# First full version of the two-layer trunk: looped five-engine kernel with split float32r matmuls, windowed sink attention, pooling and gated FFN

A Trainium2 kernel in raw Bass, reviewed for correctness before it was run.

## The reference

~~~python
import math
import jax, jax.numpy as jnp
from jax import lax
import numpy as np
D_MODEL = 1024
BATCH = 1
SEQ = 512
DEPTH = 2
CHUNK = 64
HEAD_DIM = 64
ATTN_WIDTH = D_MODEL // 2
N_Q_HEADS = ATTN_WIDTH // HEAD_DIM
N_KV_HEADS = 2
GQA_GROUP = N_Q_HEADS // N_KV_HEADS
WINDOW = 128
WINDOW_CHUNKS = WINDOW // CHUNK
POOL_WIDTH = D_MODEL - ATTN_WIDTH
POOL_WINDOWS = (2, 4, 8, 16)
N_POOL_GROUPS = len(POOL_WINDOWS)
POOL_GROUP_WIDTH = POOL_WIDTH // N_POOL_GROUPS
NUM_BUCKETS = 32
MAX_DISTANCE = 128
D_FF = (8 * D_MODEL + 3 * 256 - 1) // (3 * 256) * 256
IN_WIDTH = N_Q_HEADS * HEAD_DIM + 2 * N_KV_HEADS * HEAD_DIM + POOL_WIDTH
EPS = 1e-6
NEG = -1e30
kernel_name = "hybrid_swa_sink_pool_trunk"
def _rmsnorm(x, g):
    xf = x.astype(jnp.float32)
    y = xf * lax.rsqrt(jnp.mean(xf * xf, axis=-1, keepdims=True) + EPS)
    return (y * g.astype(jnp.float32)).astype(x.dtype)
def _t5_bucket(rel):
    half = NUM_BUCKETS // 2
    ret = jnp.where(rel > 0, half, 0)
    n = jnp.abs(rel)
    max_exact = half // 2
    n_safe = jnp.maximum(n, 1).astype(jnp.float32)
    large = max_exact + (jnp.log(n_safe / max_exact) / math.log(MAX_DISTANCE / max_exact)
                         * (half - max_exact)).astype(jnp.int32)
    large = jnp.minimum(large, half - 1)
    return ret + jnp.where(n < max_exact, n, large)
def _band_bias(rel_bias):
    qi = jnp.arange(CHUNK, dtype=jnp.int32)[:, None]
    kn = jnp.arange(WINDOW, dtype=jnp.int32)[None, :]
    rel = kn - (WINDOW_CHUNKS - 1) * CHUNK - qi
    b = rel_bias.astype(jnp.float32)[_t5_bucket(rel)]
    return jnp.transpose(b, (2, 0, 1)).reshape(N_KV_HEADS, GQA_GROUP, CHUNK, WINDOW)
def _window_sink_attention(q, k, v, sink, bias):
    b, s, _ = q.shape
    nc = s // CHUNK
    q = q.reshape(b, nc, CHUNK, N_KV_HEADS, GQA_GROUP, HEAD_DIM)
    k = k.reshape(b, nc, CHUNK, N_KV_HEADS, HEAD_DIM)
    v = v.reshape(b, nc, CHUNK, N_KV_HEADS, HEAD_DIM)
    def band(t):
        parts = [jnp.pad(t, ((0, 0), (j, 0), (0, 0), (0, 0), (0, 0)))[:, :nc]
                 for j in range(WINDOW_CHUNKS - 1, -1, -1)]
        return jnp.concatenate(parts, axis=2)
    kb, vb = band(k), band(v)
    sc = jnp.einsum('bcqkgd,bcnkd->bkgcqn', q, kb).astype(jnp.float32) * (HEAD_DIM ** -0.5)
    sc = sc + bias[None, :, :, None]
    key_chunk = (jnp.arange(nc)[:, None] - (WINDOW_CHUNKS - 1)
                 + jnp.arange(WINDOW)[None, :] // CHUNK)
    valid = (key_chunk >= 0)[:, None, :]
    sc = jnp.where(valid, sc, NEG)
    sk = sink.astype(jnp.float32).reshape(N_KV_HEADS, GQA_GROUP)[None, :, :, None, None, None]
    m = jnp.maximum(jnp.max(sc, axis=-1, keepdims=True), sk)
    p = jnp.exp(sc - m)
    probs = p / (jnp.sum(p, axis=-1, keepdims=True) + jnp.exp(sk - m))
    o = jnp.einsum('bkgcqn,bcnkd->bcqkgd', probs.astype(v.dtype), vb)
    return o.reshape(b, s, ATTN_WIDTH)
def _multiscale_pool(p, w_pool, scale):
    b, s, _ = p.shape
    pg = p.reshape(b, s, N_POOL_GROUPS, POOL_GROUP_WIDTH)
    pf = pg.astype(jnp.float32)
    cs = jnp.cumsum(pf, axis=1)
    t = jnp.arange(1, s + 1, dtype=jnp.float32)
    means = []
    for g, w in enumerate(POOL_WINDOWS):
        c = cs[:, :, g]
        lag = jnp.pad(c, ((0, 0), (w, 0), (0, 0)))[:, :s]
        cnt = jnp.minimum(t, float(w))[None, :, None]
        means.append((c - lag) / cnt)
    d = (jnp.stack(means, axis=2) - pf).astype(p.dtype)
    y = jnp.einsum('bsgc,gce->bsge', d, w_pool)
    return y.reshape(b, s, POOL_WIDTH) * scale
def setup_inputs(seed: int = 0) -> dict:
    key = jax.random.key(seed)
    ks = jax.random.split(key, 14)
    f = jnp.float32
    nrm = lambda k, shape, s: jax.random.normal(k, shape, f) * s
    return {
        "x": nrm(ks[0], (BATCH, SEQ, D_MODEL), 1.0),
        "w_in": nrm(ks[1], (DEPTH, D_MODEL, IN_WIDTH), D_MODEL ** -0.5),
        "w_o": nrm(ks[2], (DEPTH, D_MODEL, D_MODEL), D_MODEL ** -0.5),
        "attn_sink": nrm(ks[3], (DEPTH, N_Q_HEADS), 0.5),
        "rel_bias": nrm(ks[4], (NUM_BUCKETS, N_Q_HEADS), 0.5),
        "pool_w": nrm(ks[5], (DEPTH, N_POOL_GROUPS, POOL_GROUP_WIDTH, POOL_GROUP_WIDTH), POOL_GROUP_WIDTH ** -0.5),
        "pool_scale": 1.0 + nrm(ks[6], (DEPTH, POOL_WIDTH), 0.05),
        "norm_mix": 1.0 + nrm(ks[7], (DEPTH, D_MODEL), 0.05),
        "norm_ffn": 1.0 + nrm(ks[8], (DEPTH, D_MODEL), 0.05),
        "w_gate": nrm(ks[9], (DEPTH, D_MODEL, D_FF), D_MODEL ** -0.5),
        "w_up": nrm(ks[10], (DEPTH, D_MODEL, D_FF), D_MODEL ** -0.5),
        "w_down": nrm(ks[11], (DEPTH, D_FF, D_MODEL), D_FF ** -0.5),
        "norm_final": 1.0 + nrm(ks[12], (D_MODEL,), 0.05),
    }
def reference(x, w_in, w_o, attn_sink, rel_bias, pool_w, pool_scale, norm_mix, norm_ffn,
              w_gate, w_up, w_down, norm_final):
    bias = _band_bias(rel_bias)
    nq = N_Q_HEADS * HEAD_DIM
    nkv = N_KV_HEADS * HEAD_DIM
    for l in range(DEPTH):
        h = _rmsnorm(x, norm_mix[l])
        z = h @ w_in[l]
        q = z[..., :nq]
        k = z[..., nq:nq + nkv]
        v = z[..., nq + nkv:nq + 2 * nkv]
        p = z[..., nq + 2 * nkv:]
        a = _window_sink_attention(q, k, v, attn_sink[l], bias)
        m = _multiscale_pool(p, pool_w[l], pool_scale[l])
        x = x + jnp.concatenate([a, m], axis=-1) @ w_o[l]
        h = _rmsnorm(x, norm_ffn[l])
        x = x + (jax.nn.silu(h @ w_gate[l]) * (h @ w_up[l])) @ w_down[l]
    return _rmsnorm(x, norm_final)
_drawn_inputs = setup_inputs
def setup_inputs(seed=0):
    import zlib
    import numpy as np
    out = dict(_drawn_inputs(seed))
    spreads = {}
    factors = {'attn_sink': 8.0}
    for name, (base, spread) in spreads.items():
        noise = np.random.default_rng([zlib.crc32(name.encode()), seed]).standard_normal(out[name].shape)
        drawn = base * np.exp(spread * noise) if base else spread * noise
        out[name] = __import__('jax').numpy.asarray(drawn.astype(out[name].dtype))
    for name, factor in factors.items():
        out[name] = (out[name] * factor).astype(out[name].dtype)
    return out
~~~

## The kernel

A first version; none has passed the check yet.

The kernel runs both layers in one launch, keeping the residual stream transposed in SBUF and streaming 128-column weight units through two slots. Each operand of the large matmuls is split into a float32r high part and a remainder, and three products are accumulated to recover near-fp32 accuracy. Attention, pooling and the last four input-projection units are interleaved on the five engines. Hand-written monotone semaphores with absolute counts let hardware loops replace unrolled code.

~~~python
from contextlib import ExitStack
import numpy as np
import concourse.bass as bass
from concourse import mybir
F32 = mybir.dt.float32
F32R = mybir.dt.float32r
ALU = mybir.AluOpType
ACT = mybir.ActivationFunctionType
AX_X = mybir.AxisListType.X
P = 128
S = 512
D = 1024
L = 2
KT = D // P
CH = 64
NC = S // CH
HD = 64
NQ = 8
WIN = 128
NB = 32
POOL_W = (2, 4, 8, 16)
NG = len(POOL_W)
PAD = 16
FF = 2816
FT = FF // P
FH = FT // 2
IN_W = 1280
EPS = 1e-6
NEG = -1e30
REL = CH + WIN - 1
NT = NQ // 2
U_IN, U_O, U_GU, U_DN = IN_W // P, KT, FT, KT
U_FFN = U_GU + U_DN
UL = U_IN + U_O + 2 * U_FFN
FREE = 2
def bucket_table():
    rel = np.arange(REL) - (WIN - 1)
    half, exact = NB // 2, NB // 4
    n = np.abs(rel)
    large = exact + (np.log(np.maximum(n, 1).astype(np.float32) / np.float32(exact))
                     / np.float32(np.log(128 / exact)) * np.float32(half - exact)).astype(np.int32)
    b = np.where(rel > 0, half, 0) + np.where(n < exact, n, np.minimum(large, half - 1))
    return (np.arange(NB)[:, None] == b[None, :]).astype(np.float32)
def pool_counts():
    t = np.arange(1, PAD + 1, dtype=np.float32)
    return (np.float32(1) / np.minimum(t[None, :], np.array(POOL_W, np.float32)[:, None])).astype(np.float32)
def build(nc, x, w_in, w_o, attn_sink, rel_bias, pool_w, pool_scale, norm_mix, norm_ffn,
          w_gate, w_up, w_down, norm_final, onehot, inv_counts, identity, out):
    ctx = ExitStack()
    with ctx:
        def sb(name, shape, dt=F32):
            return ctx.enter_context(nc.sbuf_tensor(name, shape, dt))
        def sem(name):
            return ctx.enter_context(nc.semaphore(name))
        ctx.enter_context(nc.allow_non_contiguous_dma(reason="small parameters, once"))
        xT = sb("xT", [P, KT, S])
        x_hi = sb("x_hi", [P, KT, S], F32R)
        x_lo = sb("x_lo", [P, KT, S], F32R)
        a_hi = sb("a_hi", [P, FH, S], F32R)
        a_lo = sb("a_lo", [P, FH, S], F32R)
        raw = sb("raw", [P, 2, FH * P])
        w_hi = sb("w_hi", [P, 2, FH * P], F32R)
        w_lo = sb("w_lo", [P, 2, FH * P], F32R)
        square = sb("square", [P, 2, S])
        square_sum = sb("square_sum", [P, S])
        rms = sb("rms", [P, S])
        rstd = sb("rstd", [P, S])
        work = sb("work", [P, S // P * D])
        x_tok = work[:, :].rearrange("p (t d) -> p t d", d=D)
        qT = work[:, 0:NT * S].rearrange("p (c t q) -> p c t q", t=NT, q=CH)
        score = work[:, NT * S:(NT + 2) * S].rearrange("p (c j k) -> p c j k", j=NT, k=WIN)
        prob = work[:, (NT + 2) * S:(NT + 4) * S].rearrange("p (c j k) -> p c j k", j=NT, k=WIN)
        kT = sb("kT", [P, CH + S])
        vT = sb("vT", [P, CH + S])
        v_band = sb("v_band", [P, NC, P])
        bias = sb("bias", [P, NT, WIN])
        bias_first = sb("bias_first", [P, NT, WIN])
        probT = sb("probT", [P, 2, S])
        neg_max = sb("neg_max", [P, NC, NT])
        row_max = sb("row_max", [P, NC, NT])
        sink_arg = sb("sink_arg", [P, NC, NT])
        sink_exp = sb("sink_exp", [P, NC, NT])
        row_sum = sb("row_sum", [P, NC, NT])
        denom = sb("denom", [P, NC, NT])
        inv_denom = sb("inv_denom", [P, NC, NT])
        pool_in = sb("pool_in", [P, PAD + S])
        win_a = sb("win_a", [P, PAD + S])
        win_b = sb("win_b", [P, PAD + S])
        head_mean = sb("head_mean", [P, PAD])
        pool_d = sb("pool_d", [P, S])
        gate = sb("gate", [P, S])
        sig = sb("sig", [P, S])
        silu = sb("silu", [P, S])
        silu_r = sb("silu_r", [P, S])
        act = sb("act", [P, S])
        ones = sb("ones", [P, P])
        ident = sb("ident", [P, P])
        eps = sb("eps", [P, 1])
        onehot_sb = sb("onehot_sb", [NB, REL])
        rel_sb = sb("rel_sb", [NB, NQ])
        rel_cols = sb("rel_cols", [NB, NQ, CH])
        bias_rows = sb("bias_rows", [P, NT, REL])
        inv_cnt = sb("inv_cnt", [P, NG, PAD])
        gains = sb("gains", [P, (2 * L + 1) * KT])
        pool_w_sb = sb("pool_w_sb", [P, L, NG, P])
        scales = sb("scales", [P, L * NG])
        sinks = sb("sinks", [P, L, NQ])
        sink_rows = sb("sink_rows", [P, L, NT])
        neg_sink = sb("neg_sink", [P, L, NT])
        pool_wl = sb("pool_wl", [P, NG, P])
        bias_dram = nc.dram_tensor("bias_scratch", (P * NT * REL,), F32)
        def bank(name):
            return ctx.enter_context(nc.psum_tensor(name, [P, S], F32))
        acc = [bank("acc0"), bank("acc1")]
        ps_norm = bank("ps_norm")
        ps_pair = ctx.enter_context(nc.psum_tensor("ps_pair", [P, 2, S], F32))
        ps_score = [ps_pair[:, 0, :], ps_pair[:, 1, :]]
        ps_probT = bank("ps_probT")
        ps_o = bank("ps_o")
        ps_pool = bank("ps_pool")
        x_loaded = sem("x_loaded")
        params_loaded = sem("params_loaded")
        const_set = sem("const_set")
        setup_dve = sem("setup_dve")
        bias_cols_ready = sem("bias_cols_ready")
        bias_rows_psum = sem("bias_rows_psum")
        bias_rows_ready = sem("bias_rows_ready")
        bias_stored = sem("bias_stored")
        bias_loaded = sem("bias_loaded")
        x_turned = sem("x_turned")
        waits_passed = sem("waits_passed")
        loaded = [sem("loaded0"), sem("loaded1")]
        hi_split = sem("hi_split")
        lo_split = sem("lo_split")
        unit_done = sem("unit_done")
        acc_read = sem("acc_read")
        x_updated = sem("x_updated")
        x_hi_ready = sem("x_hi_ready")
        x_split = sem("x_split")
        squared = sem("squared")
        square_added = sem("square_added")
        sum_ready = sem("sum_ready")
        rms_ready = sem("rms_ready")
        rstd_ready = sem("rstd_ready")
        v_turned = sem("v_turned")
        v_band_ready = sem("v_band_ready")
        scores_done = sem("scores_done")
        scores_biased = sem("scores_biased")
        max_found = sem("max_found")
        neg_max_ready = sem("neg_max_ready")
        sink_arg_ready = sem("sink_arg_ready")
        probs_ready = sem("probs_ready")
        denom_ready = sem("denom_ready")
        inv_denom_ready = sem("inv_denom_ready")
        probs_scaled = sem("probs_scaled")
        probs_turned = sem("probs_turned")
        probT_ready = sem("probT_ready")
        heads_done = sem("heads_done")
        heads_hi = sem("heads_hi")
        heads_split = sem("heads_split")
        window_step = sem("window_step")
        pool_d_ready = sem("pool_d_ready")
        head_mean_ready = sem("head_mean_ready")
        pool_body = sem("pool_body")
        pool_mapped = sem("pool_mapped")
        pool_hi = sem("pool_hi")
        pool_split = sem("pool_split")
        pool_wl_ready = sem("pool_wl_ready")
        sig_ready = sem("sig_ready")
        silu_ready = sem("silu_ready")
        silu_r_ready = sem("silu_r_ready")
        act_hi = sem("act_hi")
        act_split = sem("act_split")
        y_ready = sem("y_ready")
        y_turned = sem("y_turned")
        y_tok = [sem("y_tok_dve"), sem("y_tok_act")]
        out_stored = sem("out_stored")
        IN_DMAS = (1, 1, 2, 2, 2, 2, 1, 1, 1, 1)
        O_DMAS = 3
        slot_before_o = sum(IN_DMAS[0::2])
        slot_before_ffn = slot_before_o + O_DMAS * U_O // 2
        slot_layer = slot_before_ffn + U_FFN
        assert sum(IN_DMAS[1::2]) == slot_before_o
        N_PARAMS = 7 + 2 * L + 1
        WINDOW_STEPS = sum(g + 1 for g in range(NG))
        def ds1(i):
            return i if isinstance(i, int) else bass.ds(i, 1)
        def column(t, i):
            return t[:, i:i + 1] if isinstance(i, int) else t[:, bass.ds(i, 1)]
        def apart(e):
            e.sem_inc(waits_passed, 1)
        block = ctx.enter_context(nc.Block())
        O0 = U_IN
        F0 = [U_IN + U_O, U_IN + U_O + U_FFN]
        D0 = [F0[0] + U_GU, F0[1] + U_GU]
        @block.sync
        def _(sp):
            def load(n, slot, tiles, pairs):
                sp.wait_ge(hi_split, n + 1)
                sp.wait_ge(lo_split, n + 1)
                apart(sp)
                for dst, src in pairs:
                    sp.dma_start(dst, src).then_inc(loaded[slot], 16)
            def slot_view(slot, tiles):
                return raw[:, slot, 0:tiles * P].rearrange("p (k n) -> p k n", n=P)
            for tt in range(S // P):
                sp.dma_start(x_tok[:, tt, :], x[0, tt * P:(tt + 1) * P, :]).then_inc(x_loaded, 16)
            with sp.Fori(0, L) as l:
                w_l = w_in[bass.ds(l, 1)].rearrange("o (k p) n -> p (o k) n", p=P)
                for u in range(U_IN):
                    v = slot_view(u % 2, KT)
                    if u < 2:
                        pairs = [(v, w_l[:, :, (4 + u) * P:(5 + u) * P])]
                    elif u < 2 + NT:
                        t = u - 2
                        pairs = [(v[:, :, g * HD:(g + 1) * HD],
                                  w_l[:, :, (t + NT * g) * HD:(t + NT * g + 1) * HD]) for g in range(2)]
                    else:
                        pairs = [(v, w_l[:, :, u * P:(u + 1) * P])]
                    load(l * UL + u, u % 2, KT, pairs)
                w_l = w_o[bass.ds(l, 1)]
                with sp.Fori(0, U_O // 2) as i:
                    for s in range(2):
                        v = slot_view(s, KT)
                        cols = bass.ds(i * (2 * P) + s * P, P)
                        pairs = [(v[g * HD:(g + 1) * HD, 0:NT, :],
                                  w_l[:, g * NT * HD:(g + 1) * NT * HD, cols]
                                  .rearrange("o (t d) n -> d (o t) n", d=HD)) for g in range(2)]
                        pairs += [(v[:, NT:KT, :], w_l[:, NT * P:D, cols].rearrange("o (t p) n -> p (o t) n", p=P))]
                        load(l * UL + i * 2 + (O0 + s), s, KT, pairs)
                for half in range(2):
                    with sp.Fori(0, FH) as f:
                        for s, w in enumerate((w_gate, w_up)):
                            src = w[bass.ds(l, 1), :, bass.ds(f * P + half * FH * P, P)]
                            load(l * UL + f * 2 + (F0[half] + s), s, KT,
                                 [(slot_view(s, KT), src.rearrange("o (k p) n -> p (o k) n", p=P))])
                    with sp.Fori(0, U_DN // 2) as i:
                        for s in range(2):
                            src = w_down[bass.ds(l, 1), half * FH * P:(half + 1) * FH * P,
                                         bass.ds(i * (2 * P) + s * P, P)]
                            load(l * UL + i * 2 + (D0[half] + s), s, FH,
                                 [(slot_view(s, FH), src.rearrange("o (k p) n -> p (o k) n", p=P))])
            for tt in range(S // P):
                for half in y_tok:
                    sp.wait_ge(half, tt + 1)
                sp.dma_start(out[0, tt * P:(tt + 1) * P, :], x_tok[:, tt, :]).then_inc(out_stored, 16)
            sp.wait_ge(out_stored, 16 * (S // P))
        @block.scalar
        def _(a):
            for dst, src in ((ident[:, :], identity), (onehot_sb[:, :], onehot), (rel_sb[:, :], rel_bias),
                             (inv_cnt[:, :, :], inv_counts.partition_broadcast(P)),
                             (sinks[:, :, :], attn_sink.partition_broadcast(P)),
                             (pool_w_sb[:, :, :, :], pool_w.rearrange("l g c e -> c l g e")),
                             (scales[:, :], pool_scale.rearrange("l (g e) -> e (l g)", e=P))):
                a.dma_start(dst, src).then_inc(params_loaded, 16)
            for l in range(L):
                a.dma_start(gains[:, 2 * l * KT:(2 * l + 1) * KT], norm_mix[l].rearrange("(k p) -> p k", p=P)).then_inc(params_loaded, 16)
                a.dma_start(gains[:, (2 * l + 1) * KT:(2 * l + 2) * KT], norm_ffn[l].rearrange("(k p) -> p k", p=P)).then_inc(params_loaded, 16)
            a.dma_start(gains[:, 2 * L * KT:], norm_final.rearrange("(k p) -> p k", p=P)).then_inc(params_loaded, 16)
            a.sem_inc(hi_split, FREE)
            def split_hi(n, slot, tiles, load_count):
                a.wait_ge(loaded[slot], load_count * 16)
                a.wait_ge(unit_done, n + 1)
                a.activation(w_hi[:, slot, 0:tiles * P], raw[:, slot, 0:tiles * P], ACT.Copy).then_inc(hi_split, 1)
            def x_post(event, tile, gain_row):
                a.activation(x_hi[:, ds1(tile), :], xT[:, ds1(tile), :], ACT.Copy,
                             scale=column(gains, gain_row * KT + tile)).then_inc(x_hi_ready, 1)
            def x_square(event, tile, slot):
                n = event * KT + tile
                a.wait_ge(square_added, n + 1)
                apart(a)
                a.activation(square[:, slot, :], xT[:, ds1(tile), :], ACT.Square).then_inc(squared, 1)
            def root(event):
                a.wait_ge(sum_ready, event + 1)
                a.activation(rms[:, :], ps_norm[:, :], ACT.Sqrt, scale=1.0 / D, bias=eps[:, 0:1]).then_inc(rms_ready, 1)
            a.wait_ge(const_set, 1)
            a.wait_ge(params_loaded, 16 * N_PARAMS)
            for k in range(KT):
                a.wait_ge(x_updated, k + 1)
                x_post(0, k, 0)
                x_square(0, k, k % 2)
            a.wait_ge(bias_rows_ready, 1)
            a.dma_start(bias_dram.ap().rearrange("(p n) -> p n", p=P), bias_rows[:, :, :].rearrange("p j n -> p (j n)")).then_inc(bias_stored, 16)
            a.wait_ge(bias_stored, 16)
            row = NT * REL
            for h in range(2):
                shifted = bass.AP(bias_dram, h * CH * row + CH - 1, [[row - 1, CH], [REL, NT], [1, WIN]])
                a.dma_start(bias[h * CH:(h + 1) * CH, :, :], shifted).then_inc(bias_loaded, 16)
            with a.Fori(0, L) as l:
                n0 = l * UL
                lc = l * slot_layer
                count = [0, 0]
                def next_in(u):
                    count[u % 2] += IN_DMAS[u]
                    split_hi(n0 + u, u % 2, KT, lc + count[u % 2])
                next_in(0)
                next_in(1)
                root(l * 2)
                for u in range(2, U_IN - NG + 2):
                    next_in(u)
                def exps(c):
                    n = l * NC + c
                    a.wait_ge(neg_max_ready, n + 1)
                    if c >= 2:
                        a.wait_ge(probs_turned, n - 1)
                    for j in range(NT):
                        a.activation(prob[:, c % 2, j, :], score[:, c % 2, j, :], ACT.Exp,
                                     bias=neg_max[:, c, j:j + 1], accum_out=row_sum[:, c, j:j + 1])
                    a.wait_ge(sink_arg_ready, n + 1)
                    a.activation(sink_exp[:, c, :], sink_arg[:, c, :], ACT.Exp).then_inc(probs_ready, 1)
                def probs_out(c):
                    n = l * NC + c
                    a.wait_ge(probs_turned, n + 1)
                    if c >= 2:
                        a.wait_ge(heads_done, n - 1)
                    a.activation(probT[:, c % 2, :], ps_probT[:, :], ACT.Copy).then_inc(probT_ready, 1)
                def heads_out(c):
                    n = l * NC + c
                    a.wait_ge(heads_done, n + 1)
                    a.activation(a_hi[:, 0:NT, c * CH:(c + 1) * CH],
                                 ps_o[:, 0:NT * CH].rearrange("p (t q) -> p t q", t=NT), ACT.Copy).then_inc(heads_hi, 1)
                def pool_out(g):
                    a.wait_ge(pool_mapped, l * NG + g + 1)
                    a.activation(a_hi[:, NT + g, :], ps_pool[:, :], ACT.Copy,
                                 scale=column(scales, l * NG + g)).then_inc(pool_hi, 1)
                for c in range(NC + 3):
                    if c < NC:
                        exps(c)
                    if 1 <= c < NC + 1:
                        probs_out(c - 1)
                    if 2 <= c < NC + 2:
                        heads_out(c - 2)
                    if c % 2 == 1 and c // 2 < NG:
                        g = c // 2
                        if U_IN - NG + 2 + g < U_IN:
                            next_in(U_IN - NG + 2 + g)
                        else:
                            s = g % 2
                            split_hi(n0 + O0 + s, s, KT, lc + slot_before_o + O_DMAS)
                    if c % 2 == 0 and c >= 4:
                        pool_out(c // 2 - 2)
                def split_hi_ffn(u, slot, tiles, i, before):
                    split_hi(n0 + u, slot, tiles, lc + i + before)
                def o_pair(i, last):
                    for s in range(2):
                        a.wait_ge(acc_read, n0 + i * 2 + (O0 + s + 1 + FREE))
                        x_post(l * 2 + 1, i * 2 + s, l * 2 + 1)
                        x_square(l * 2 + 1, i * 2 + s, s)
                        if last:
                            split_hi(n0 + F0[0] + s, s, KT, lc + slot_before_ffn + 1)
                        else:
                            split_hi(n0 + i * 2 + (O0 + 2 + s), s, KT, lc + i * O_DMAS + (slot_before_o + 2 * O_DMAS))
                with a.Fori(0, U_O // 2 - 1) as i:
                    o_pair(i, False)
                o_pair(U_O // 2 - 1, True)
                root(l * 2 + 1)
                def glu_pair(half, f, last):
                    before = slot_before_ffn + half * U_FFN // 2
                    n = l * (2 * FH) + f + half * FH
                    a.wait_ge(acc_read, n0 + f * 2 + (F0[half] + 1 + FREE))
                    a.activation(sig[:, :], gate[:, :], ACT.Sigmoid).then_inc(sig_ready, 1)
                    nxt = [D0[half], D0[half] + 1] if last else [F0[half] + 2, F0[half] + 3]
                    i = 0 if last else f
                    tiles = FH if last else KT
                    cnt = before + (FH + 1 if last else 2)
                    at = n0 + nxt[0] if last else n0 + f * 2 + nxt[0]
                    split_hi(at, 0, tiles, lc + i + cnt)
                    a.wait_ge(acc_read, n0 + f * 2 + (F0[half] + 2 + FREE))
                    a.activation(a_hi[:, ds1(f), :], act[:, :], ACT.Copy).then_inc(act_hi, 1)
                    split_hi(at + 1, 1, tiles, lc + i + cnt)
                def down_pair(half, i, last):
                    before = slot_before_ffn + half * U_FFN // 2 + FH
                    for s in range(2):
                        if half == 1:
                            a.wait_ge(acc_read, n0 + i * 2 + (D0[half] + s + 1 + FREE))
                            x_post(l * 2 + 2, i * 2 + s, l * 2 + 2)
                            x_square(l * 2 + 2, i * 2 + s, s)
                        if not last:
                            split_hi(n0 + i * 2 + (D0[half] + 2 + s), s, FH, lc + i + (before + 2))
                        elif half == 0:
                            split_hi(n0 + F0[1] + s, s, KT, lc + before + U_DN // 2 + 1)
                for half in range(2):
                    with a.Fori(0, FH - 1) as f:
                        glu_pair(half, f, False)
                    glu_pair(half, FH - 1, True)
                    with a.Fori(0, U_DN // 2 - 1) as i:
                        down_pair(half, i, False)
                    down_pair(half, U_DN // 2 - 1, True)
            root(2 * L)
            for tt in range(S // P):
                for h in range(2):
                    n = 2 * tt + h
                    a.wait_ge(y_turned, n + 1)
                    if h == 1:
                        a.activation(x_tok[:, tt, h * S:(h + 1) * S], ps_score[h][:, :], ACT.Copy).then_inc(y_tok[1], 1)
        @block.gpsimd
        def _(g_):
            p = g_
            p.memset(ones[:, :], 1.0)
            p.memset(eps[:, :], EPS)
            p.memset(kT[:, 0:CH], 0.0)
            p.memset(vT[:, 0:CH], 0.0)
            p.memset(pool_in[:, 0:PAD], 0.0)
            p.memset(win_a[:, 0:PAD], 0.0)
            p.memset(win_b[:, 0:PAD], 0.0).then_inc(const_set, 1)
            p.sem_inc(lo_split, FREE)
            p.sem_inc(square_added, FREE)
            def split_lo(n, slot, tiles):
                p.wait_ge(hi_split, n + 1 + FREE)
                p.tensor_tensor(w_lo[:, slot, 0:tiles * P], raw[:, slot, 0:tiles * P],
                                w_hi[:, slot, 0:tiles * P].bitcast(F32), ALU.subtract).then_inc(lo_split, 1)
            def add_square(event, tile, slot, first=False):
                n = event * KT + tile
                p.wait_ge(squared, n + 1)
                if first:
                    p.wait_ge(sum_ready, event)
                    apart(p)
                    p.tensor_copy(square_sum[:, :], square[:, slot, :]).then_inc(square_added, 1)
                else:
                    p.wait_ge(square_added, n + FREE)
                    p.tensor_tensor(square_sum[:, :], square_sum[:, :], square[:, slot, :], ALU.add).then_inc(square_added, 1)
            for k in range(KT):
                add_square(0, k, k % 2, first=(k == 0))
            with p.Fori(0, L) as l:
                n0 = l * UL
                for u in range(U_IN - NG + 2):
                    split_lo(n0 + u, u % 2, KT)
                ws = l * WINDOW_STEPS
                step = [0]
                def windows(g):
                    p.wait_ge(acc_read, n0 + (U_IN - NG + g + 1 + FREE))
                    p.wait_ge(pool_d_ready, l * NG + g)
                    src = pool_in
                    for e in range(g + 1):
                        dst = (win_a, win_b)[e % 2]
                        if e:
                            p.wait_ge(window_step, ws + step[0])
                        sh = 1 << e
                        p.tensor_tensor(dst[:, PAD:PAD + S], src[:, PAD:PAD + S], src[:, PAD - sh:PAD + S - sh],
                                        ALU.add).then_inc(window_step, 1)
                        step[0] += 1
                        src = dst
                def scale_probs(c):
                    n = l * NC + c
                    p.wait_ge(inv_denom_ready, n + 1)
                    p.tensor_tensor(prob[:, c % 2, :, :], prob[:, c % 2, :, :],
                                    inv_denom[:, c, :].unsqueeze(2).to_broadcast([P, NT, WIN]), ALU.mult).then_inc(probs_scaled, 1)
                for c in range(NC):
                    scale_probs(c)
                    if c % 2 == 1:
                        windows(c // 2)
                        u = U_IN - NG + 2 + c // 2
                        split_lo(n0 + u, u % 2, KT)
                def o_pair(i, last):
                    for s in range(2):
                        add_square(l * 2 + 1, i * 2 + s, s, first=(s == 0 and isinstance(i, int) and i == 0))
                        split_lo(n0 + i * 2 + (O0 + 2 + s), s, KT)
                o_pair(0, False)
                with p.Fori(1, U_O // 2) as i:
                    o_pair(i, False)
                def glu_pair(half, f, last):
                    n = l * (2 * FH) + f + half * FH
                    tiles = FH if last else KT
                    at = n0 + f * 2 + (F0[half] + 2)
                    p.wait_ge(sig_ready, n + 1)
                    p.tensor_tensor(silu[:, :], gate[:, :], sig[:, :], ALU.mult).then_inc(silu_ready, 1)
                    split_lo(at, 0, tiles)
                    p.wait_ge(silu_ready, n + 1)
                    p.tensor_tensor(silu_r[:, :], silu[:, :], rstd[:, :], ALU.mult).then_inc(silu_r_ready, 1)
                    split_lo(at + 1, 1, tiles)
                def down_pair(half, i, last):
                    for s in range(2):
                        if half == 1:
                            add_square(l * 2 + 2, i * 2 + s, s, first=(s == 0 and isinstance(i, int) and i == 0))
                        if not last or half == 0:
                            split_lo(n0 + i * 2 + (D0[half] + 2 + s), s, KT if last else FH)
                for half in range(2):
                    with p.Fori(0, FH - 1) as f:
                        glu_pair(half, f, False)
                    glu_pair(half, FH - 1, True)
                    down_pair(half, 0, False)
                    with p.Fori(1, U_DN // 2 - 1) as i:
                        down_pair(half, i, False)
                    down_pair(half, U_DN // 2 - 1, True)
        @block.tensor
        def _(pe):
            pe.sem_inc(unit_done, FREE)
            pe.wait_ge(params_loaded, 16 * N_PARAMS)
            for tt in range(S // P):
                pe.wait_ge(x_loaded, 16 * (S // P))
            for k in range(KT):
                if k >= 2:
                    pe.wait_ge(x_updated, k - 1)
                for tt in range(S // P):
                    mm = pe.transpose(ps_score[k % 2][:, tt * P:(tt + 1) * P], x_tok[:, tt, k * P:(k + 1) * P], ident[:, :])
                mm.then_inc(x_turned, 1)
            pe.wait_ge(bias_cols_ready, 1)
            for j in range(NT):
                dst = (ps_probT, ps_o)[j // 2][:, (j % 2) * 256:(j % 2) * 256 + REL]
                mm = pe.matmul(dst, rel_cols[:, 2 * j:2 * j + 2, :].rearrange("b h q -> b (h q)"), onehot_sb[:, :],
                               start=True, stop=True)
            mm.then_inc(bias_rows_psum, 1)
            def unit(n, slot, tiles, hi, lo, ready=None, order=None, skip_wait=False, part=None):
                order = order or list(range(tiles))
                lo_k, hi_k = part or (0, tiles)
                if lo_k == 0:
                    pe.wait_ge(lo_split, n + 1 + FREE)
                    pe.wait_ge(acc_read, n + 1)
                for at in range(lo_k, hi_k):
                    k = order[at]
                    if ready:
                        ready(k)
                    cols = slice(k * P, (k + 1) * P)
                    terms = ((w_hi, hi), (w_hi, lo), (w_lo, hi))
                    for m, (w, r) in enumerate(terms):
                        mm = pe.matmul(acc[slot][:, :], w[:, slot, cols], r[:, k, :],
                                       start=(at == 0 and m == 0), stop=(at == tiles - 1 and m == 2))
                if hi_k == tiles:
                    mm.then_inc(unit_done, 1)
            def x_ready(event):
                return lambda k: pe.wait_ge(x_split, event * KT + k + 1)
            def sum_squares(event):
                pe.wait_ge(square_added, event * KT + KT + FREE)
                pe.wait_ge(rms_ready, event)
                pe.matmul(ps_norm[:, :], ones[:, :], square_sum[:, :], start=True, stop=True).then_inc(sum_ready, 1)
            with pe.Fori(0, L) as l:
                n0 = l * UL
                e0 = l * 2
                unit(n0, 0, KT, x_hi, x_lo, ready=x_ready(e0))
                sum_squares(e0)
                for u in range(1, U_IN - NG):
                    unit(n0 + u, u % 2, KT, x_hi, x_lo)
                pe.wait_ge(acc_read, n0 + (2 + FREE))
                for c in range(NC):
                    mm = pe.transpose(ps_score[c // 4][:, (c % 4) * P:(c % 4 + 1) * P], vT[:, c * CH:c * CH + WIN], ident[:, :])
                mm.then_inc(v_turned, 1)
                def scores(c):
                    n = l * NC + c
                    if c == 0:
                        pe.wait_ge(acc_read, n0 + (U_IN - NG + FREE))
                        pe.wait_ge(v_band_ready, l + 1)
                    else:
                        pe.wait_ge(scores_biased, n)
                    for j in range(NT):
                        g, t = j // 2, 2 * (j % 2)
                        part = slice(g * HD, (g + 1) * HD)
                        mm = pe.matmul(ps_score[g][:, (j % 2) * WIN:(j % 2 + 1) * WIN], qT[part, c, t:t + 2, :].rearrange("d t q -> d (t q)"),
                                       kT[part, c * CH:c * CH + WIN], start=True, stop=True)
                    mm.then_inc(scores_done, 1)
                def turn_probs(c):
                    n = l * NC + c
                    pe.wait_ge(probs_scaled, n + 1)
                    pe.wait_ge(probT_ready, n)
                    for j in range(NT):
                        mm = pe.transpose(ps_probT[:, j * P:(j + 1) * P], prob[:, c % 2, j, :], ident[:, :])
                    mm.then_inc(probs_turned, 1)
                def values(c):
                    n = l * NC + c
                    pe.wait_ge(probT_ready, n + 1)
                    pe.wait_ge(heads_split, n)
                    for g in range(2):
                        mm = pe.matmul(ps_o[g * HD:(g + 1) * HD, 0:2 * P], v_band[:, c, g * HD:(g + 1) * HD],
                                       probT[:, c % 2, g * 2 * P:(g + 1) * 2 * P], start=True, stop=True)
                    mm.then_inc(heads_done, 1)
                def map_pool(g):
                    n = l * NG + g
                    pe.wait_ge(pool_d_ready, n + 1)
                    pe.wait_ge(pool_split, n)
                    if g == 0:
                        pe.wait_ge(pool_wl_ready, l + 1)
                    pe.matmul(ps_pool[:, :], pool_wl[:, g, :], pool_d[:, :], start=True, stop=True).then_inc(pool_mapped, 1)
                for c in range(NC + 2):
                    if c < NC:
                        scores(c)
                    if c < NC:
                        u = U_IN - NG + c // 2
                        unit(n0 + u, u % 2, KT, x_hi, x_lo, part=((c % 2) * KT // 2, (c % 2 + 1) * KT // 2))
                    if 1 <= c <= NC:
                        turn_probs(c - 1)
                    if c >= 2:
                        values(c - 2)
                    if c % 2 == 1 and c >= 3:
                        map_pool(c // 2 - 1)
                pool_first = list(range(NT, KT)) + list(range(NT))
                def o_pair(i, first):
                    def ready(k):
                        pe.wait_ge(pool_split, l * NG + NG) if k >= NT else pe.wait_ge(heads_split, l * NC + NC)
                    for s in range(2):
                        unit(n0 + i * 2 + (O0 + s), s, KT, a_hi, a_lo, order=pool_first,
                             ready=ready if first and s == 0 else None)
                o_pair(0, True)
                with pe.Fori(1, U_O // 2) as i:
                    o_pair(i, False)
                def glu_pair(half, f, first):
                    unit(n0 + f * 2 + F0[half], 0, KT, x_hi, x_lo, ready=x_ready(e0 + 1) if first else None)
                    if first:
                        sum_squares(e0 + 1)
                    unit(n0 + f * 2 + (F0[half] + 1), 1, KT, x_hi, x_lo)
                def down_pair(half, i, first):
                    def ready(k):
                        pe.wait_ge(act_split, l * (2 * FH) + half * FH + k + 1)
                    for s in range(2):
                        unit(n0 + i * 2 + (D0[half] + s), s, FH, a_hi, a_lo, ready=ready if first and s == 0 else None)
                for half in range(2):
                    if half == 0:
                        glu_pair(0, 0, True)
                    with pe.Fori(1 - half, FH) as f:
                        glu_pair(half, f, False)
                    down_pair(half, 0, True)
                    with pe.Fori(1, U_DN // 2) as i:
                        down_pair(half, i, False)
            sum_squares(2 * L)
            pe.wait_ge(y_ready, KT)
            for tt in range(S // P):
                for h in range(2):
                    n = 2 * tt + h
                    if tt:
                        pe.wait_ge(y_tok[h], tt)
                    for k in range(KT // 2):
                        mm = pe.transpose(ps_score[h][:, k * P:(k + 1) * P],
                                          xT[:, h * KT // 2 + k, tt * P:(tt + 1) * P], ident[:, :])
                    mm.then_inc(y_turned, 1)
        @block.vector
        def _(v):
            v.sem_inc(acc_read, FREE)
            def x_lo_part(event, tile, gain_row):
                v.wait_ge(x_hi_ready, event * KT + tile + 1)
                v.scalar_tensor_tensor(x_lo[:, ds1(tile), :], xT[:, ds1(tile), :], column(gains, gain_row * KT + tile),
                                       x_hi[:, ds1(tile), :].bitcast(F32), ALU.mult, ALU.subtract).then_inc(x_split, 1)
            v.wait_ge(params_loaded, 16 * N_PARAMS)
            for k in range(KT):
                v.wait_ge(x_turned, k + 1)
                v.tensor_copy(xT[:, k, :], ps_score[k % 2][:, :]).then_inc(x_updated, 1)
                x_lo_part(0, k, 0)
            v.tensor_copy(rel_cols[:, :, :], rel_sb[:, :].unsqueeze(2).to_broadcast([NB, NQ, CH])).then_inc(bias_cols_ready, 1)
            s2 = sinks[:, :, :].rearrange("p l (j h) -> p l j h", h=2)
            for h in range(2):
                part = slice(h * CH, (h + 1) * CH)
                v.tensor_copy(sink_rows[part, :, :], s2[part, :, :, h]).then_inc(setup_dve, 1)
            v.wait_ge(setup_dve, 2)
            v.tensor_scalar(neg_sink[:, :, :], sink_rows[:, :, :], -1.0, None, ALU.mult).then_inc(setup_dve, 1)
            v.wait_ge(bias_rows_psum, 1)
            for j in range(NT):
                src = (ps_probT, ps_o)[j // 2][:, (j % 2) * 256:(j % 2) * 256 + REL]
                last = v.tensor_copy(bias_rows[:, j, :], src)
            last.then_inc(bias_rows_ready, 1)
            def invert_rms(event):
                v.wait_ge(rms_ready, event + 1)
                v.reciprocal(rstd[:, :], rms[:, :]).then_inc(rstd_ready, 1)
                v.wait_ge(rstd_ready, event + 1)
                apart(v)
            def times_rstd(n, slot, dst, chunks=False):
                v.wait_ge(unit_done, n + 1 + FREE)
                src, r = acc[slot][:, :], rstd[:, :]
                if chunks:
                    src, r = (t.rearrange("p (c q) -> p c q", q=CH) for t in (src, r))
                v.tensor_tensor(dst, src, r, ALU.mult).then_inc(acc_read, 1)
            def bias_setup():
                v.wait_ge(bias_loaded, 32)
                v.tensor_copy(bias_first[:, :, :], bias[:, :, :]).then_inc(setup_dve, 1)
                v.wait_ge(setup_dve, 4)
                v.memset(bias_first[:, :, 0:CH], NEG).then_inc(setup_dve, 1)
                v.wait_ge(setup_dve, 5)
            bias_setup()
            with v.Fori(0, L) as l:
                n0 = l * UL
                e0 = l * 2
                v.tensor_copy(pool_wl[:, :, :], pool_w_sb[:, bass.ds(l, 1), :, :].rearrange("p o g e -> p (o g) e")).then_inc(pool_wl_ready, 1)
                invert_rms(e0)
                times_rstd(n0, 0, kT[:, CH:CH + S])
                times_rstd(n0 + 1, 1, vT[:, CH:CH + S])
                for t in range(NT):
                    times_rstd(n0 + 2 + t, t % 2, qT[:, :, t, :], chunks=True)
                v.wait_ge(v_turned, l + 1)
                for h in range(2):
                    last = v.tensor_copy(v_band[:, h * NT:(h + 1) * NT, :].rearrange("p c d -> p (c d)"), ps_score[h][:, :])
                last.then_inc(v_band_ready, 1)
                def biased(c):
                    n = l * NC + c
                    v.wait_ge(scores_done, n + 1)
                    if c >= 2:
                        v.wait_ge(probs_ready, n - 1)
                    v.scalar_tensor_tensor(score[:, c % 2, :, :].rearrange("p (g t) k -> p g (t k)", g=2), ps_pair[:, :, 0:2 * WIN],
                                           HD ** -0.5, (bias_first if c == 0 else bias)[:, :, :].rearrange("p (g t) k -> p g (t k)", g=2),
                                           ALU.mult, ALU.add).then_inc(scores_biased, 1)
                    v.wait_ge(scores_biased, n + 1)
                    v.tensor_reduce(row_max[:, c, :], score[:, c % 2, :, :], AX_X, ALU.max).then_inc(max_found, 1)
                    v.wait_ge(max_found, n + 1)
                    v.scalar_tensor_tensor(neg_max[:, c, :], row_max[:, c, :], -1.0,
                                           neg_sink[:, bass.ds(l, 1), :].rearrange("p o j -> p (o j)"),
                                           ALU.mult, ALU.min).then_inc(neg_max_ready, 1)
                    v.wait_ge(neg_max_ready, n + 1)
                    v.tensor_tensor(sink_arg[:, c, :], sink_rows[:, bass.ds(l, 1), :].rearrange("p o j -> p (o j)"),
                                    neg_max[:, c, :], ALU.add).then_inc(sink_arg_ready, 1)
                def normaliser(c):
                    n = l * NC + c
                    v.wait_ge(probs_ready, n + 1)
                    v.tensor_tensor(denom[:, c, :], row_sum[:, c, :], sink_exp[:, c, :], ALU.add).then_inc(denom_ready, 1)
                    v.wait_ge(denom_ready, n + 1)
                    v.reciprocal(inv_denom[:, c, :], denom[:, c, :]).then_inc(inv_denom_ready, 1)
                def heads_lo(c):
                    v.wait_ge(heads_hi, l * NC + c + 1)
                    cols = slice(c * CH, (c + 1) * CH)
                    v.tensor_tensor(a_lo[:, 0:NT, cols], ps_o[:, 0:NT * CH].rearrange("p (t q) -> p t q", t=NT),
                                    a_hi[:, 0:NT, cols].bitcast(F32), ALU.subtract).then_inc(heads_split, 1)
                def pool_diff(g):
                    n = l * NG + g
                    total = (win_a, win_b)[g % 2]
                    v.wait_ge(window_step, l * WINDOW_STEPS + sum(range(1, g + 2)))
                    v.wait_ge(pool_mapped, n)
                    v.scalar_tensor_tensor(pool_d[:, PAD:S], total[:, 2 * PAD:PAD + S], 1.0 / POOL_W[g],
                                           pool_in[:, 2 * PAD:PAD + S], ALU.mult, ALU.subtract)
                    v.tensor_tensor(head_mean[:, :], total[:, PAD:2 * PAD], inv_cnt[:, g, :], ALU.mult).then_inc(head_mean_ready, 1)
                    v.wait_ge(head_mean_ready, n + 1)
                    v.tensor_tensor(pool_d[:, 0:PAD], head_mean[:, :], pool_in[:, PAD:2 * PAD], ALU.subtract).then_inc(pool_d_ready, 1)
                def pool_lo(g):
                    v.wait_ge(pool_hi, l * NG + g + 1)
                    v.scalar_tensor_tensor(a_lo[:, NT + g, :], ps_pool[:, :], column(scales, l * NG + g),
                                           a_hi[:, NT + g, :].bitcast(F32), ALU.mult, ALU.subtract).then_inc(pool_split, 1)
                biased(0)
                for c in range(NC + 3):
                    if c + 1 < NC:
                        biased(c + 1)
                    if c < NC:
                        normaliser(c)
                    if 2 <= c < NC + 2:
                        heads_lo(c - 2)
                    if c % 2 == 1 and c // 2 < NG:
                        u = U_IN - NG + c // 2
                        if c // 2:
                            v.wait_ge(pool_d_ready, l * NG + c // 2)
                        times_rstd(n0 + u, u % 2, pool_in[:, PAD:PAD + S])
                    if c % 2 == 0 and 2 <= c <= NC:
                        pool_diff(c // 2 - 1)
                    if c % 2 == 0 and c >= 4:
                        pool_lo(c // 2 - 2)
                def x_add(n, slot, event, tile, gain_row):
                    v.wait_ge(unit_done, n + 1 + FREE)
                    ins = v.tensor_tensor(xT[:, ds1(tile), :], acc[slot][:, :], xT[:, ds1(tile), :], ALU.add)
                    ins.then_inc(acc_read, 1)
                def o_pair(i):
                    for s in range(2):
                        x_add(n0 + i * 2 + (O0 + s), s, e0 + 1, i * 2 + s, e0 + 1)
                        x_lo_part(e0 + 1, i * 2 + s, e0 + 1)
                with v.Fori(0, U_O // 2) as i:
                    o_pair(i)
                invert_rms(e0 + 1)
                for half in range(2):
                    with v.Fori(0, FH) as f:
                        n = l * (2 * FH) + f + half * FH
                        times_rstd(n0 + f * 2 + F0[half], 0, gate[:, :])
                        v.wait_ge(silu_r_ready, n + 1)
                        v.wait_ge(unit_done, n0 + f * 2 + (F0[half] + 2 + FREE))
                        v.tensor_tensor(act[:, :], acc[1][:, :], silu_r[:, :], ALU.mult).then_inc(acc_read, 1)
                        v.wait_ge(act_hi, n + 1)
                        v.tensor_tensor(a_lo[:, bass.ds(f, 1), :], act[:, :], a_hi[:, bass.ds(f, 1), :].bitcast(F32),
                                        ALU.subtract).then_inc(act_split, 1)
                    with v.Fori(0, U_DN // 2) as i:
                        for s in range(2):
                            x_add(n0 + i * 2 + (D0[half] + s), s, e0 + 2, i * 2 + s, e0 + 2)
                            if half == 1:
                                x_lo_part(e0 + 2, i * 2 + s, e0 + 2)
            invert_rms(2 * L)
            for k in range(KT):
                v.scalar_tensor_tensor(xT[:, k, :], xT[:, k, :], column(gains, 2 * L * KT + k), rstd[:, :],
                                       ALU.mult, ALU.mult).then_inc(y_ready, 1)
            for tt in range(S // P):
                v.wait_ge(y_turned, 2 * tt + 1)
                v.tensor_copy(x_tok[:, tt, 0:S], ps_score[0][:, :]).then_inc(y_tok[0], 1)
_INS = ["x", "w_in", "w_o", "attn_sink", "rel_bias", "pool_w", "pool_scale", "norm_mix", "norm_ffn",
        "w_gate", "w_up", "w_down", "norm_final"]
def kernel(**inputs):
    import concourse.bacc as _bacc
    from concourse.bass_utils import run_bass_kernel_spmd as _run
    nc = _bacc.Bacc("TRN2", target_bir_lowering=False, num_devices=1)
    data = {name: np.ascontiguousarray(inputs[name]) for name in _INS}
    data |= {"onehot": bucket_table(), "inv_counts": pool_counts(), "identity": np.eye(P, dtype=np.float32)}
    arrays = {f"in_{name}_dram": a for name, a in data.items()}
    args = [nc.dram_tensor(name, a.shape, mybir.dt.from_np(a.dtype), kind="ExternalInput").ap()
            for name, a in arrays.items()]
    args.append(nc.dram_tensor("out_0_dram", (1, S, D), F32, kind="ExternalOutput").ap())
    build(nc, *args)
    return _run(nc, [arrays], core_ids=[0]).results[0]["out_0_dram"]
~~~

## The check

The check is the build for the chip, then a run in the instruction-level simulator with its race detector on. The run must end, and the outputs must be finite and agree with the reference within bounds. The ways it can end:

A. it passes
B. a data race: two accesses to the same memory (SBUF, PSUM or DRAM) that nothing orders, a PSUM bank conflict among them
C. a semaphore race: a wait that different increments can meet, or an increment or clear that is not ordered with a wait and can change what the wait sees
D. deadlock or hang: instructions wait on each other for ever, whether the build finds the cycle, the simulator stops, or the run times out
E. NaN or inf turns up in an output or on the way
F. wrong values: finite, but they differ from the reference by more than the check allows
G. a read of memory that was never written or still holds another tile's data, or an access out of bounds
H. the build refuses the kernel: no space, an operand or instruction that the hardware rules do not allow, or a check of the builder such as low-precision accumulation
I. the chip stops the program with an error

## The review, before the run

**Weight slots.** `load` waits for `hi_split` and `lo_split` at `n + 1`. With `FREE = 2` this means unit n-2 has left `raw`. `split_hi` waits for `unit_done` at `n + 1`, so the PE has left `w_hi` and `w_lo`. `split_lo` follows through `hi_split`. UL = 10 + 8 + 60 = 78 is even, so slot parity holds across layers.

**Load counts.** IN_DMAS gives 7 per slot, the o units add 12 (19), and the FFN adds 30 (49 = `slot_layer`).
- Next gate unit: `before + 2 + f`, or 21 + f. Correct.
- First down unit: 19 + 11 + 1. Correct.
- Second half's first gate unit: 30 + 4 + 1 = 35 = 34 + 1. Correct.

Every wait needs the full total of the DMAs in flight on that semaphore, so no partial count can satisfy it.

**Accumulators.** One `acc_read` increment per unit, all from DVE in unit order: k, v, four q, four pool, eight o, then gate/up and down. ACT's offsets (`O0 + s + 1 + FREE` and the like) match.

**Attention interleave, traced for c = 0..10.**
- PE's unit 8 at c=4 needs Pool's split at c=1, which needs ACT's `next_in(8)`. That needs unit 6, finished by PE at c=1.
- `turn_probs(2)` at c=3 needs `normaliser(2)`, which follows `biased(3)`. PE has already issued `scores(3)`.
- `map_pool(3)` at c=9 needs `pool_diff(3)` and `pool_lo(2)`, both at DVE c=8.

No cycle found. The glu chain also closes: `silu_r` precedes `split_lo(at + 1)`.

**PSUM.** Eight banks exactly.
- In the layer loop `ps_o` and `ps_pool` are read by ACT, then by DVE after `heads_hi`/`pool_hi`. PE returns only after `heads_split`/`pool_split`.
- The two 64-row score tiles write different banks, as the Trainium skill's PSUM page requires.
- Groups sharing a bank are single start/stop matmuls on disjoint columns or partition halves, so cleared written-bits do no harm.

**Reused SBUF.**
- `work` changes from x tokens to q/score/prob and back, each time behind PE completion.
- `score` waits for `probs_ready`; `prob` for `probs_turned`; `probT` for `heads_done`.
- `pool_in` waits for `pool_d_ready`, which includes Pool's `window_step`.
- `gate`, `sig` and `silu_r` are protected through `silu_r_ready` and the next `acc_read`.
- `xT` is rewritten only after `rms_ready`, which follows ACT's squares.
- `square_sum` waits for `sum_ready`.
- Same-engine dependent reads on DVE and Pool have a direct or transitive wait.

**Reads of unwritten data.** Pads of `kT`, `vT`, `pool_in` and `win_*` are memset before any `lo_split` increment. `ones` is ordered through `square_added`, and `eps` through `const_set`. The shifted bias read ends at element 97728 of 97792.

**Layout.** Score row h*64+q of pair j is head 2j+h, matching `sink_rows` and `bias_rows`. The q loads pair head t with t+4, and the w_o loads use the same order. Pool windows 2, 4, 8, 16 and the 16-entry count table match the reference.

**Numerics.** The masked first chunk is 0 + NEG, and exp gives 0. The sink enters both the maximum and the denominator. Bucket edges at 16, 32 and 64 come out exactly in float32.

**Space.** About 204.8 kB per partition, against roughly 213 kB usable according to the Trainium skill's SBUF page.

**Engine rules.** Pool never touches PSUM. DVE has at most one PSUM tensor input, and its tensor inputs start in one quadrant.

**Least trusted.** The loop-indexed operands. `x_add` mixes `xT[:, ds1(tile), :]` ([P,1,S]) with `acc[slot][:, :]` ([P,S]), as do `x_square` and the `a_hi`/`a_lo` writes. `column(gains, ...)` makes a register-addressed per-partition scalar. Elsewhere the author flattens the unit dimension explicitly. Element counts agree, so a builder that compares sizes accepts this, while one that compares ranks would refuse it. Second is the reliance on in-order completion for signals attached to the last instruction of a batch, as in `exps`, `pool_diff` and the memsets.

A 0.56, B 0.11, C 0.03, D 0.06, E 0.02, F 0.06, G 0.03, H 0.12, I 0.01

Forecast: A

## The result

The version passed the check.

## Why

The pass shows that the builder accepted the program, the run ended, the race detector raised nothing, and the outputs were within bounds. No earlier try and no run with a part left out is shown, so the reasons below come from the code. Every slip named is not run.

**Weight slots.** Slot parity holds because a layer has 78 units. `split_hi` waits `a.wait_ge(unit_done, n + 1)`. With two increments given by `pe.sem_inc(unit_done, FREE)`, this means unit n-2, the last user of that slot, has finished. A wait for `n` would guarantee only unit n-3, and ACT could overwrite `w_hi` under the PE's reads.

**Load totals.** `slot_layer` is 7 + 12 + 30 = 49 DMAs per slot. Each `a.wait_ge(loaded[slot], load_count * 16)` asks for the full total issued so far on that slot, and `load` issues the next batch only after both splits have freed `raw`. A count one too small would let the split read a tile still arriving. One too large at the final load could never be met.

**Accumulation cut in halves.** Units 6 to 9 are issued as two `part` calls, with scores between them and, for units 7 to 9, transposes and value products too. Only `unit` writes the `acc` banks, so no other `start=True` clears the bits of an open group. `pe.wait_ge(acc_read, n + 1)` orders the next use of a bank after DVE's read.

**Shared PSUM reads.** In the layer loop ACT reads `ps_o` and `ps_pool` first; there DVE reads them only after `heads_hi` or `pool_hi`, and the PE returns only after `heads_split` or `pool_split`. Letting the PE return on the ACT signal would race with DVE's subtraction.

**Pool buffers.** DVE overwrites `pool_in` after `v.wait_ge(pool_d_ready, l * NG + c // 2)`. At the first group of layer 1 no further wait is needed: DVE's own earlier `pool_diff` already waited for the tenth `window_step` of layer 0, which covers Pool's reads, and DVE's later wait for its own `rstd_ready` in `invert_rms` covers the reads of `pool_diff` itself. Pool waits for `pool_d_ready` before rewriting `win_a` and `win_b`.

**Progress through attention.** At c=1 the PE finishes unit 6 before `turn_probs(0)`. ACT can then split unit 8, Pool follows in the same trip, and the PE needs it only at c=4. `scores(c)` stands first in PE trips 0 to 7, so DVE's early `biased(c + 1)` is fed before the PE waits for that trip's probabilities.

**Layout and numbers.** With `g, t = j // 2, 2 * (j % 2)`, score row h*64+q is head 2j+h, as in `sink_rows` and `bias_rows`. The w_o loads put head 4g+t on the matching partitions. Swapping the two head pairings would give finite but wrong values.

**Not settled.** The pass does not say how much margin the bounds leave, nor whether three float32r products are needed. `waits_passed` is incremented by `apart` and never awaited; what removing those calls would do is unknown.

## On a chip

The run was in the simulator, so accuracy and timing on a chip remain open. The Trainium skill's ScalarE activation page describes Sqrt and Exp as table approximations with loose error budgets and advises measuring where precision matters; `root` and `exps` depend on them. Nothing shown measures the rounding of the Copy into float32r tiles on silicon.

## The review in hindsight

The forecast was right. The deciding step was counting with real numbers: the 49 DMAs per slot and layer, the 78 units per layer, and one `acc_read` per unit in order, followed by the trip-by-trip trace of c = 0..10.

The place trusted least, operands of shape [P,1,S] beside [P,S] in `x_add`, was accepted by the build. Giving it 0.12 for H was reasonable, since nothing in the code settles how the builder compares shapes.

One sentence is loose: "Pads of `kT`, `vT`, `pool_in` and `win_*` are memset before any `lo_split` increment." The first increments come from `p.sem_inc(lo_split, FREE)`, a bare semaphore operation that does not show the memsets have finished. What protects the readers is that the PE waits for `n + 1 + FREE`, which needs a real `split_lo` queued behind the memsets on Pool; that `split_lo` also follows an ACT split issued after `a.wait_ge(const_set, 1)`. The conclusion stands. The review also passed over `apart` and `waits_passed` without a word.

## What to carry to other kernels

In a kernel with absolute semaphore counts across hardware loops, write the total per loop and per layer for each semaphore, then check the first trip, the last trip and the peeled trips against it. Where counters start with free credits, check that each wait for unit n's data asks for the credits plus n + 1, so that unit n's own instruction, and not a credit or an earlier unit, must satisfy it. Where an accumulation is cut and other matmuls run in between, check that nothing else starts a group or a transpose in its bank.
